# A change to a kernel

A Trainium2 kernel in raw Bass. Each change is traced through the code before it is run; then its result is given, and at the end why.

## The inputs

From the reference program:

~~~python
D_MODEL = 1024
BATCH = 1
SEQ = 1024
DEPTH = 2
CHUNK = 64
Q_BLOCK = 128
EPS = 1e-6
A_HEADS = D_MODEL // 128
A_HEAD_DIM = 64
A_V_DIM = 2 * A_HEAD_DIM
B_HEAD_DIM = 64
B_Q_HEADS = D_MODEL // B_HEAD_DIM
B_KV_HEADS = 4
B_GROUP = B_Q_HEADS // B_KV_HEADS
WINDOW = 128
WINDOW_CHUNKS = WINDOW // CHUNK
D_FF = 4 * D_MODEL
N_A = (DEPTH + 1) // 2
N_B = DEPTH - N_A
kernel_name = "yoco_diffattn_swa_sink_alibi_trunk"
_drawn_inputs = setup_inputs
def setup_inputs(seed: int = 0) -> dict:
    key = jax.random.key(seed)
    ks = jax.random.split(key, 24)
    f32 = jnp.float32
    res_scale = (2.0 * DEPTH) ** -0.5
    def nrm(k, shape, scale):
        return jax.random.normal(k, shape, f32) * scale
    def gain(k, shape):
        return 1.0 + 0.05 * jax.random.normal(k, shape, f32)
    a_qkv_out = 2 * A_HEADS * 2 * A_HEAD_DIM + A_HEADS * A_V_DIM
    return {
        "x": jax.random.normal(ks[0], (BATCH, SEQ, D_MODEL), f32),
        "attn_norm_g": gain(ks[1], (DEPTH, D_MODEL)),
        "mlp_norm_g": gain(ks[2], (DEPTH, D_MODEL)),
        "a_w_qkv": nrm(ks[3], (N_A, D_MODEL, a_qkv_out), D_MODEL ** -0.5),
        "a_q_norm_g": gain(ks[4], (N_A, A_HEAD_DIM)),
        "a_k_norm_g": gain(ks[5], (N_A, A_HEAD_DIM)),
        "a_lambda_q1": nrm(ks[6], (N_A, A_HEAD_DIM), 0.1),
        "a_lambda_k1": nrm(ks[7], (N_A, A_HEAD_DIM), 0.1),
        "a_lambda_q2": nrm(ks[8], (N_A, A_HEAD_DIM), 0.1),
        "a_lambda_k2": nrm(ks[9], (N_A, A_HEAD_DIM), 0.1),
        "a_subln_g": gain(ks[10], (N_A, A_V_DIM)),
        "a_w_o": nrm(ks[11], (N_A, A_HEADS * A_V_DIM, D_MODEL), (A_HEADS * A_V_DIM) ** -0.5 * res_scale),
        "kv_norm_g": gain(ks[12], (D_MODEL,)),
        "w_kv": nrm(ks[13], (D_MODEL, 2 * B_KV_HEADS * B_HEAD_DIM), D_MODEL ** -0.5),
        "kv_k_norm_g": gain(ks[14], (B_HEAD_DIM,)),
        "b_w_q": nrm(ks[15], (N_B, D_MODEL, B_Q_HEADS * B_HEAD_DIM), D_MODEL ** -0.5),
        "b_q_norm_g": gain(ks[16], (N_B, B_HEAD_DIM)),
        "b_sinks": nrm(ks[17], (N_B, B_Q_HEADS), 1.0),
        "b_w_o": nrm(ks[18], (N_B, B_Q_HEADS * B_HEAD_DIM, D_MODEL), (B_Q_HEADS * B_HEAD_DIM) ** -0.5 * res_scale),
        "mlp_w_up": nrm(ks[19], (DEPTH, D_MODEL, D_FF), D_MODEL ** -0.5),
        "mlp_w_down": nrm(ks[20], (DEPTH, D_FF, D_MODEL), D_FF ** -0.5 * res_scale),
    }
def setup_inputs(seed=0):
    import zlib
    import numpy as np
    out = dict(_drawn_inputs(seed))
    spreads = {}
    factors = {'a_q_norm_g': 3.183,
     'a_k_norm_g': 2.784,
     'a_lambda_q1': 5.37,
     'a_lambda_k2': 8.0,
     'kv_norm_g': 7.11,
     'kv_k_norm_g': 8.0,
     'b_q_norm_g': 8.0,
     'b_sinks': 8.0}
    for name, (base, spread) in spreads.items():
        noise = np.random.default_rng([zlib.crc32(name.encode()), seed]).standard_normal(out[name].shape)
        drawn = base * np.exp(spread * noise) if base else spread * noise
        out[name] = __import__('jax').numpy.asarray(drawn.astype(out[name].dtype))
    for name, factor in factors.items():
        out[name] = (out[name] * factor).astype(out[name].dtype)
    return out
~~~

## The kernel

This version passes the check below. Parts that the changes do not touch are left out, as marked.

~~~python
from contextlib import ExitStack
import concourse.bass as bass
import numpy as np
from concourse import mybir
ALU = mybir.AluOpType
ACT = mybir.ActivationFunctionType
F32 = mybir.dt.float32
F32R = mybir.dt.float32r
I32 = mybir.dt.int32
AX_X = mybir.AxisListType.X
P = 128
D = 1024
S = 1024
KC = D // P
NB = S // P
HALF = S // 2
NH = D // P
# ... lines 18 to 20 left out
CH = 64
# ... lines 22 to 25 left out
NP = 2 * NU
# ... lines 27 to 36 left out
O_STEP = 4
# ... lines 38 to 40 left out
def plan_a(first_use, attn, tail, qkv):
    uses = {}
    n = first_use
    for s in range(NB):
        if (s == 0 and tail) or (s > 0 and attn):
# ... lines 46 to 53 stand in the diff
                uses["o", i] = n
                n += 1
    return uses, n
def plan_b(first0, first1, steps, has_lag):
    uses = {}
# ... lines 59 to 88 left out
def trunk(nc, io):
    ctx = ExitStack()
    with ctx:
        def sb(name, shape, dt=F32, scope=ctx):
            return scope.enter_context(nc.sbuf_tensor(name, shape, dt))
        def sem(name):
            return ctx.enter_context(nc.semaphore(name))
# ... lines 96 to 164 left out
        a_hi = sb("a_hi", [P, KC, S], F32R)
        a_lo = sb("a_lo", [P, KC, S], F32R)
# ... lines 167 to 221 left out
        oT = xT
        head_out = [oT[:, KC - 1, :].rearrange("p (b n) -> p b n", n=P), oraw[:, :, :]]
# ... lines 224 to 230 left out
        const_in, made, made2, made3 = sem("const_in"), sem("made"), sem("made2"), sem("made3")
        small_mm, sinks_done, lam_exp = sem("small_mm"), sem("sinks_done"), sem("lam_exp")
        x_half_in = [sem(f"x_half_in{i}") for i in range(2)]
        x_tr, x_hi_done, x_staged, x_bank_free = sem("x_tr"), sem("x_hi_done"), sem("x_staged"), sem("x_bank_free")
# ... lines 235 to 251 stand in the diff
        x_sq, ss_added, x_summed = sem("x_sq"), sem("ss_added"), sem("x_summed")
        wo_half = sem("wo_half")
        x_parked = [sem(f"x_parked{i}") for i in range(2)]
        op_hi, op_split = sem("op_hi"), sem("op_split")
# ... lines 256 to 277 left out
        def chunk_of(t, c, half):
            cols = slice(HALF * half, HALF * (half + 1))
            if isinstance(c, int):
                return t[:, c, cols]
            return t[:, bass.ds(c, 1), cols].rearrange("p a n -> p (a n)")
        def one(t, c):
            return t[:, c:c + 1] if isinstance(c, int) else t[:, bass.ds(c, 1)]
# ... lines 285 to 296 left out
        def uses_a(h, attn, tail, qkv):
            if isinstance(h, int) and h == -1:
                k = 18
            elif isinstance(h, int) and h == 0:
                k = 3
            else:
                k = -1
            plan, _ = plan_a(k, attn, tail, qkv)
            return {key: (n % 2, h * 9 + n // 2, h * 18 + n) for key, n in plan.items()}
# ... lines 306 to 330 left out
        FINAL = ((0, 0, "P2"), (1, 1, "P5"), (1, 0, "P4"), (0, 1, "P3"))
        def rsqrt_guess(dve, out, vec, n):
            v, sh = vec[:, 0:n], chain_s[:, 0:n]
            dve.drain()
            dve.tensor_scalar(sh, v.bitcast(I32), 1, None, ALU.logical_shift_right)
            dve.drain()
            return dve.tensor_scalar(out.bitcast(I32), sh, -1.0, float(0x5F3759DF), ALU.mult, ALU.add)
        def rsqrt_steps(eng, out, vec, t, n):
            v, t, half_v = vec[:, 0:n], t[:, 0, 0:n], t[:, 1, 0:n]
            for i in range(3):
                if i:
                    eng.drain()
# ... lines 343 to 345 left out
                eng.drain()
                eng.tensor_tensor(t, t, half_v, ALU.mult)
                eng.drain()
                eng.tensor_scalar(t, t, 1.5, None, ALU.add)
                eng.drain()
# ... lines 351 to 358 left out
        def wa_rows(part, pair, even):
            if even and pair == 0:
                return wa_even[:, part, :, :]
            return (wa_hi, wa_lo)[part][:, 2 * pair:2 * pair + 2, :]
        def qkv_bank(h, s):
            return pv if isinstance(h, int) and h < 0 and s % 2 == 0 else proj
        def score_cols(j, lo):
            first = HALF * (j % 2) + 256 * (j // 2)
            return score[0][:, first + lo:first + 256]
        def uses_b(g, lag, proj_on, which):
            if isinstance(g, int) and g == 0:
                plan, _ = plan_b(0, 0, list(which), False)
                return plan
            plan, _ = plan_b(-2, -2, list(which), True)
# ... lines 373 to 376 left out
        def _(sp):
# ... lines 378 to 394 left out
            def load_wa(hq, i):
                for t in range(3):
                    sp.dma_start(wa_raw[i][:, :, t, :],
                                 wqkv[:, 2 * i:2 * i + 2, t, bass.ds(hq * P, P)]).then_inc(wa_in[i], 16)
# ... lines 399 to 407 left out
            with sp.Fori(1, NH) as hq:
                for i in range(4):
                    sp.wait_ge(wa_lo_done, hq * 4 + (i - 3))
# ... lines 411 to 413 left out
            def segment(seg):
# ... lines 415 to 434 left out
                if seg == 0:
                    sp.wait_ge(qkv_ready, NH * NB)
# ... lines 437 to 445 left out
                sp.wait_ge(o_split, KC * seg + 5)
# ... lines 447 to 449 left out
                sp.wait_ge(o_split, KC * (seg + 1))
# ... lines 451 to 478 left out
                def store_out(m):
                    p, t = divmod(m, 4)
                    i, half, _ = FINAL[t]
# ... lines 482 to 555 left out
        def _(pool):
            pool.memset(ident[:, :], 0.0).then_inc(made, 1)
            pool.memset(ones[:, :], 1.0).then_inc(made, 1)
            for h in range(NH):
                pool.memset(slopes[:, h:h + 1], float(np.float32(2.0 ** (-8.0 * (h + 1) / NH))))
                pool.memset(k_gain[:, h:h + 1], float(np.float32(2.0 ** (8.0 * (h + 1) / NH))))
            for h in range(16):
                pool.memset(slopes[:, NH + h:NH + h + 1], float(np.float32(2.0 ** (-8.0 * (h + 1) / 16))))
# ... lines 564 to 566 left out
            def neg_distance(dist, junk, n, base, masks):
                for t, sign in ((dist, 1), (junk, -1)):
                    pool.iota(t, [[-sign, n]], base=sign * base, channel_multiplier=sign,
                              allow_small_or_imprecise_dtypes=True)
                    pool.drain()
                    pool.affine_select(out=t, in_=t, compare_op=ALU.is_ge, fill=0.0, base=-sign * base,
                                       pattern=[[sign, n]], channel_multiplier=-sign)
                pool.drain()
                pool.tensor_tensor(dist, dist, junk, ALU.add)
                for rows, cols in masks:
                    pool.drain()
                    last = pool.memset(dist[rows, cols], MASK)
                return last
            neg_distance(dist_a[:, :], p0[1][:, :], S, S - P, [(slice(0, CH), slice(S - CH, S))]).then_inc(made3, 1)
            def split_early(seg):
# ... lines 582 to 597 stand in the diff
            def head(h, par, attn, tail, qkv, more):
                for s in range(NB):
                    if s % 2 == 1 and qkv:
                        pool.wait_ge(qk_rstd, h * 4 + 4 + s // 2 + 1)
# ... lines 602 to 613 left out
            pool.wait_ge(qkv_ready, NH * NB)
            split_early(0)
            pool.wait_ge(o_rstd, NH)
# ... lines 617 to 620 left out
            def segment(seg):
# ... lines 622 to 624 left out
                def add_square(square, half, before):
                    pool.wait_ge(ss_added, before)
                    sh = ss[:, HALF * half:HALF * (half + 1)]
                    pool.tensor_tensor(sh, sh, square, ALU.add).then_inc(ss_added, 1)
                def minus(out, x, y):
                    return pool.tensor_tensor(out, x, y, ALU.subtract)
# ... lines 631 to 635 left out
                def sum_weights(n, part):
                    before = 4 * (NP * seg + n)
                    if part == 0:
# ... lines 639 to 643 left out
                        pool.wait_ge(wq_summed, before + 1)
                        minus(w_full(n, "S3"), quarter(n, 0, 0), quarter(n, 1, 0)).then_inc(wq_summed, 1)
                        minus(w_full(n, "S2"), w_full(n, "S1"), quarter(n, 0, 0)).then_inc(wq_summed, 1)
                    else:
                        pool.wait_ge(wop_split, products(seg, n, "A12"))
                        pool.wait_ge(wq_summed, before + 3)
# ... lines 650 to 696 left out
            pool.drain()
# ... lines 698 to 706 left out
            def group(g, lag):
# ... lines 708 to 717 left out
                for s in range(NB):
                    if s == 1:
                        if lag:
                            pool.wait_ge(sb_max, g * NB)
                        for j in range(GRP):
                            pool.tensor_tensor(bias_b[:, j, :], dist_b[:, :],
                                               one(slopes, g * GRP + (NH + j)).to_broadcast([P, 256]), ALU.mult)\
# ... lines 725 to 733 left out
        def _(act):
            def copy(out, in_, scale=1.0):
                return nc.scalar.activation(out, in_, ACT.Copy, scale=scale)
            act.wait_ge(gain_in, 16)
            for n in range(2 * KC):
# ... lines 739 to 741 left out
                copy(a_hi[:, c, HALF * half:HALF * (half + 1)], ps, gains[:, 0, c:c + 1]).then_inc(x_hi_done, 1)
                if n >= 4:
                    act.wait_ge(x_stored[n % 4], 16 * (n // 4))
                copy(x_stage[n % 4][:, :], ps).then_inc(x_staged, 1)
            def split_panel(panel, use, slot):
                act.wait_ge(w_in[slot], use * 16 + 16)
                if not isinstance(panel, int) or panel >= 2:
                    act.wait_ge(panel_half, panel * 2 - 2)
                copy(w_hi[slot], w_raw[slot]).then_inc(w_hi_done, 1)
            def wa_split(hq, even, first=0, end=4):
# ... lines 752 to 758 stand in the diff
                         wa_raw[i][:, :, :, :].rearrange("p k t n -> p (k t n)")).then_inc(wa_hi_done, 1)
            def exps(h, s, par, i):
                keys = P * (s + 1)
                act.wait_ge(nm_ready, h * NB + s + 1)
# ... lines 763 to 767 left out
            def high_wT(uses, s):
                for i in range(2):
                    if ("lag", s, i) in uses:
                        b, _, n = uses["lag", s, i]
# ... lines 772 to 774 left out
                        copy(wT_hi[:, 4 * i:4 * i + cols // P, :].rearrange("p a n -> p (a n)"),
                             trb[b][:, 0:cols]).then_inc(wT_hi_done, 1)
            def high_pair(uses, h, s, par):
                b, _, n = uses["pair", s]
                kp, cols = pair_of(s, par)
                act.wait_ge(tr_ready, n + 1)
                copy(qT_hi[:, cols], trb[b][:, 0:256])
                copy(kT_hi[kp][:, cols], trb[b][:, 256:512], one(k_gain, h if s == 1 else h + 1)).then_inc(pair_hi, 1)
# ... lines 783 to 805 stand in the diff
                    t = h * NB + s
                    high_wT(uses, s)
                    if attn:
                        exps(h, s, par, 0)
                    squares = tail if s == 1 else attn and s in (3, 5)
                    if squares:
                        act.wait_ge(red_done, t + NB)
                        if s == 1:
# ... lines 814 to 822 stand in the diff
                    urgent = attn and s in (5, 7)
# ... lines 824 to 830 stand in the diff
                        act.wait_ge(red_done, t + NB)
                    act.wait_ge(qkv_copied, t + NB + 1)
                    nc.scalar.activation(sq_a[:, :], qk2[:, s % 4, :], ACT.Square).then_inc(sq_done, 1)
                    if ("pair", s) in uses and not urgent:
                        high_pair(uses, h, s, par)
                    if s == 2 and more:
                        wa_split(h + 2, par == 0, 0, 1)
                    if s == O_STEP and tail:
                        evac_o(uses, h - 1)
            def evac_o(uses, h):
                for i in range(2):
                    b, _, n = uses["o", i]
                    act.wait_ge(tr_ready, n + 1)
                    copy(chunk_of(oT, h, i), trb[b][:, :], gsub[:, 0:1]).then_inc(tr_free[b], 1)
            def square_outputs(count, par, b):
                act.wait_ge(pv_free, count)
                for i in range(2):
                    last = nc.scalar.activation(sq_a[:, P * i:P * (i + 1)], head_out[par][:, b + i, :], ACT.Square,
                                                accum_out=oss[:, b + i:b + i + 1])
                last.then_inc(o_squared, 1)
            wa_split(0, True)
# ... lines 852 to 858 left out
            for i in range(2):
                b, _, n = last_uses["lag", 0, i]
                act.wait_ge(tr_ready, n + 1)
                copy(wT_hi[:, 4 * i:4 * i + 4, :].rearrange("p a n -> p (a n)"), trb[b][:, :]).then_inc(wT_hi_done, 1)
            square_outputs(NH * 4, 1, NB - 2)
            evac_o(last_uses, NH - 1)
            def wb_split(job, gain):
                act.wait_ge(wb_in, job * 16 + 16)
                if not isinstance(job, int) or job > 0:
                    act.wait_ge(pb_ready, job * NB)
                for k in range(KC):
                    copy(wb_hi[:, k, :], wb_raw[:, k, :], gains[:, gain, k:k + 1]).then_inc(wb_hi_done, 1)
            def segment(seg):
# ... lines 872 to 875 left out
                def op_of_weights(k):
# ... lines 877 to 883 left out
                    elif k < 3:
                        act.wait_ge(o_split, KC * (seg + 1))
                    else:
                        act.wait_ge(panel_half, 2 * KC * (seg + 1))
                    copy(w_part(kind, 0).rearrange("p (k n) -> p k n", n=P), w_full(n, kind)).then_inc(wop_hi, 1)
                def unit_hi(u, slot):
# ... lines 890 to 899 left out
                    copy(x_part(slot, u, 0), quad[u % 2][:, slot, :]).then_inc(op_hi, 1)
# ... lines 901 to 911 left out
                for c in range(EARLY[seg], KC):
                    if seg == 0:
                        act.wait_ge(tr_free[0], 72)
                        act.wait_ge(tr_free[1], 72)
                    else:
                        act.wait_ge(ot_free, 32)
                    copy(a_hi[:, c, :], oT[:, c, :]).then_inc(o_split_hi, 1)
# ... lines 919 to 941 left out
                def up_read(n, m):
# ... lines 943 to 951 left out
                    (relu(out, x_bank(n)) if m == 3 else copy(out, x_bank(n))).then_inc(u_copied, 1)
# ... lines 953 to 963 left out
                def refill_hi(s, h):
                    act.wait_ge(raw_in[h], 16 * (SLICES * seg + s + 1))
                    copy(refill_place(h, 0), refill_place(h, 1).bitcast(F32)).then_inc(op_hi, 1)
# ... lines 967 to 973 left out
                def last_hi(n, t):
# ... lines 975 to 978 left out
                    copy(b_hi[:, 2 * (n % 4) + i, cols], xT[:, 2 * (n % 4) + i, cols]).then_inc(b_hi_done, 1)
                def store_out(m):
# ... lines 981 to 983 left out
                    copy(ss[:, HALF * (m % 2):HALF * (m % 2 + 1)], (proj, pv)[m % 2][:, :]).then_inc(out_staged, 1)
# ... lines 985 to 1023 left out
            def raw_and_squares(n, dst, red):
# ... lines 1025 to 1029 left out
                copy(dst, rows).then_inc(pb_free, 1)
# ... lines 1031 to 1041 left out
            def steps(g, lag, proj_on, which, more=True):
                uses = uses_b(g, lag, proj_on, which)
                for s in which:
# ... lines 1045 to 1049 left out
                    for b in range(2):
                        if ("p", s, b) in uses:
                            act.wait_ge(bm_ready[b], uses["p", s, b] + 1)
                            copy(wTb_hi[:, b, :], trb[b][:, :]).then_inc(bm_hi[b], 1)
# ... lines 1054 to 1057 left out
                    if (s >= 1 or lag) and (proj_on or s == 0):
                        par, lo = (s - 1) % 2, (P if s == 1 else CH)
# ... lines 1060 to 1064 left out
                    if s >= 3 or lag:
# ... lines 1066 to 1069 left out
                        copy(dst, score[1][:, HALF:HALF + 256].rearrange("p (a n) -> p a n", a=2)).then_inc(ot_free, 1)
# ... lines 1071 to 1088 left out
        def _(dve):
# ... lines 1090 to 1095 left out
            for n in range(2 * KC):
# ... lines 1097 to 1102 left out
                if c % 2 == 0:
                    b = n // 2
                    dve.wait_ge(x_half_in[half], 64)
                    if n:
                        dve.drain()
# ... lines 1108 to 1110 left out
            def row_factors():
                dve.drain()
                nc.vector.tensor_scalar(chain_v[:, 0:NB], msq[:, :], 1.0 / D, EPS, ALU.mult, ALU.add)
                rsqrt_guess(dve, row_r[:, :], chain_v, NB)
                dve.drain()
                rsqrt_steps(dve, row_r[:, :], chain_v, chain_t, NB)
                return nc.vector.tensor_scalar(msq[:, :], chain_v[:, 0:NB], EPS, None, ALU.mult)
            def wa_split(hq, even, first=0, end=4):
                for i in range(first, end):
                    dve.wait_ge(wa_hi_done, hq * 4 + i + 1)
                    low(wa_rows(1, i, even).rearrange("p k n -> p (k n)"),
                        wa_raw[i][:, :, :, :].rearrange("p k t n -> p (k t n)"),
                        wa_rows(0, i, even).rearrange("p k n -> p (k n)")).then_inc(wa_lo_done, 1)
            wa_split(0, True)
# ... lines 1125 to 1133 left out
            dve.drain()
# ... lines 1135 to 1137 left out
            dve.drain()
            dve.wait_ge(lam_exp, 1)
            nc.vector.tensor_copy(sinks[:, :], proj[:, 16:32])
            nc.vector.tensor_tensor(neg_lam[:, :], lam_e[:, 1:2], lam_e[:, 0:1], ALU.subtract)
            dve.drain()
            nc.vector.tensor_scalar(neg_lam[:, :], neg_lam[:, :], -LAM0, None, ALU.add)
            dve.drain().then_inc(row_stats, 1)
            def split_panel(panel, use, slot):
                dve.wait_ge(w_hi_done, panel + 1)
                low(w_lo[slot], w_raw[slot], w_hi[slot]).then_inc(w_lo_done, 1)
            def head(h, par, attn, tail, qkv, more):
                uses = uses_a(h, attn, tail, qkv)
                for s in range(NB):
# ... lines 1151 to 1156 stand in the diff
                    if attn and s == 0:
                        maxima(h, s, 0)
                    if s % 2 and ("lag", s - 1, 0) in uses:
                        take_outputs(t - 2, 1 - par if s == 1 else par, (s - 3) % NB)
                    if s and attn:
# ... lines 1162 to 1173 stand in the diff
                        .then_inc(qkv_free, 1)
                    if not attn:
                        row_sums(h, s)
# ... lines 1177 to 1183 stand in the diff
                m = stat_m[:, 4 * (s % 2):4 * (s % 2) + 4]
                nc.vector.tensor_reduce(m, sq_a[:, :].rearrange("p (a d) -> p a d", d=HD), AX_X, ALU.add)\
                    .then_inc(red_done, 1)
                if s % 2 == 0 and (not isinstance(h, int) or h >= 0 or s >= 4):
                    dve.wait_ge(qk_normed, hq * 4 + s // 2 - 1)
                dve.wait_ge(red_done, t + NB + 1)
                nc.vector.tensor_scalar(chain_q[s // 2 % 2][:, 4 * (s % 2):4 * (s % 2) + 4], m, 1.0 / HD, msq[:, s:s + 1],
                                        ALU.mult, ALU.add)
                if s % 2:
                    rsqrt_guess(dve, rstd_qk[s // 2 % 2][:, :], chain_q[s // 2 % 2], 8).then_inc(qk_rstd, 1)
            def maxima(h, s, i):
                t, keys = h * NB + s, P * (s + 1)
                for c, p in ((0, p0[s % 2]), (1, p1s[i])):
                    if c and isinstance(h, int) and h == NH - 1 and s:
                        dve.wait_ge(mixed, t - 1)
                    elif c and (not isinstance(h, int) or h or s):
# ... lines 1200 to 1209 left out
            def mix(h, s, par, i):
                keys = P * (s + 1)
                dve.wait_ge(exp_done, (h * NB + s) * 2 + 2)
                nc.vector.reciprocal(rcp_a[:, :], ssum[par][:, 1, s:s + 1])
                dve.drain()
                nc.vector.scalar_tensor_tensor(out=coef_a[:, :], in0=ssum[par][:, 0, s:s + 1],
                                               scalar=neg_lam[:, 0:1], in1=rcp_a[:, :],
                                               op0=ALU.mult, op1=ALU.mult)
                dve.drain()
                p = p0[s % 2][:, 0:keys]
                nc.vector.scalar_tensor_tensor(out=p, in0=p1s[i][:, 0:keys], scalar=coef_a[:, 0:1], in1=p,
                                               op0=ALU.mult, op1=ALU.add).then_inc(mixed, 1)
            def low_pair(uses, h, s, par):
                b, _, n = uses["pair", s]
                kp, cols = pair_of(s, par)
                dve.wait_ge(pair_hi, h * 4 + 4 + s // 2)
                low(kT_lo[kp][:, cols], trb[b][:, 256:512], kT_hi[kp][:, cols], one(k_gain, h if s == 1 else h + 1))\
                    .then_inc(kT_done, 1)
                low(qT_lo[:, cols], trb[b][:, 0:256], qT_hi[:, cols]).then_inc(tr_free[b], 1)
            def last_head():
                h, par = NH - 1, 1
                uses = uses_a(h, True, True, False)
                maxima(h, 0, 0)
# ... lines 1233 to 1250 stand in the diff
                def view(w):
                    return w[:, 4 * i:4 * i + cols // P, :].rearrange("p a n -> p (a n)")
                dve.wait_ge(wT_hi_done, wt + 1)
                low(view(wT_lo), trb[b][:, 0:cols], view(wT_hi)).then_inc(tr_free[b], 1)
            def take_outputs(t, par, b):
                dve.wait_ge(pv_ready, t + 1)
                nc.vector.tensor_reduce(head_out[par][:, b:b + 2, :],
                                        pv[:, :].rearrange("p (b t n) -> p b n t", b=2, t=2), AX_X, ALU.add)\
                    .then_inc(pv_free, 1)
            def o_factors(done, par):
                dve.wait_ge(o_squared, done * 4)
                s0 = ssum[par][:, 0, :]
                nc.vector.tensor_tensor(s0sq[:, :], s0, s0, ALU.mult)
                nc.vector.tensor_scalar(chain_o[:, :], oss[:, :], 1.0 / P, None, ALU.mult)
                dve.drain()
                nc.vector.scalar_tensor_tensor(out=chain_o[:, :], in0=s0sq[:, :], scalar=EPS,
                                               in1=chain_o[:, :], op0=ALU.mult, op1=ALU.add)
                rsqrt_guess(dve, rstd_o[:, :], chain_o, NB).then_inc(o_rstd, 1)
            def wt_use(h, s, i):
                block_s = (s - 1) % NB
                before = sum(lag_banks(x) for x in range(block_s))
                return (h - 1 if s == 0 else h) * 12 + before + i
            dve.wait_ge(made3, 1)
            run_heads(dve, head, last_head)
            for i in range(2):
                low_wT(last_uses["lag", 0, i], i, NB - 1, wt_use(NH, 0, i))
            take_outputs(NH * NB - 1, 1, NB - 2)
            o_factors(NH, 1)
# ... lines 1279 to 1283 left out
            def segment(seg):
                def add(out, a, b):
                    return nc.vector.tensor_tensor(out, a, b, ALU.add)
                def minus(out, a, b):
                    return nc.vector.tensor_tensor(out, a, b, ALU.subtract)
# ... lines 1289 to 1305 left out
                dve.wait_ge(o_split, seg * KC + EARLY[seg])
                for c in range(EARLY[seg], KC):
                    dve.wait_ge(o_split_hi, seg * (KC - EARLY[0]) + c - EARLY[seg] + 1)
                    low(a_lo[:, c, :], oT[:, c, :], a_hi[:, c, :]).then_inc(o_split, 1)
# ... lines 1310 to 1326 left out
                def factors():
                    dve.wait_ge(ss_sum, 2 * seg + 1)
                    nc.vector.tensor_scalar(msq[:, :], proj[:, 0:NB], 1.0 / D, EPS, ALU.mult, ALU.add)
                    dve.drain()
                    nc.vector.reciprocal(row_r2[:, :], msq[:, :])
                    dve.drain()
# ... lines 1333 to 1350 left out
                def up_sums(n, part):
                    q = quad[n % 2]
                    dve.drain()
                    if part == 0:
                        minus(q[:, T1, :], q[:, 4, :], q[:, 0, :]).then_inc(u_summed, 1)
                        minus(q[:, 4, :], q[:, 6, :], q[:, 4, :]).then_inc(u_summed, 1)
                        dve.drain()
# ... lines 1358 to 1376 left out
                def last_lo(n, t):
                    i, half, _ = FINAL[t]
# ... lines 1379 to 1430 left out
            for s in range(NB):
# ... lines 1432 to 1434 left out
                if s == 3:
                    row_factors()
                    dve.drain().then_inc(row_stats, 1)
# ... lines 1438 to 1447 left out
            def steps(g, lag, proj_on, which, more=True):
                uses = uses_b(g, lag, proj_on, which)
                for s in which:
# ... lines 1451 to 1461 left out
                    if prev:
                        lo = P if s == 1 else CH
# ... lines 1464 to 1473 left out
                        dve.drain().then_inc(sb_max, 1)
                        sk = sinks[:, bass.ds(g_p * GRP, GRP)]
                        nc.vector.tensor_tensor(mx_b[:, :], mx_b[:, :], sk, ALU.max)
                        dve.drain()
# ... lines 1478 to 1484 left out
                    if (s >= 2 or lag) and (proj_on or s < 2):
# ... lines 1486 to 1488 left out
                        dve.drain()
                        nc.vector.reciprocal(rc_b[:, :], den_b[:, :])
                        dve.drain()
# ... lines 1492 to 1495 left out
                        dve.drain()
# ... lines 1497 to 1515 left out
        def _(pe):
            def mm(out, a, b, start, stop, **kw):
                return nc.tensor.matmul(out, a, b, start=start, stop=stop, **kw)
            def three(out, a, b, start, stop, **kw):
                mm(out, a[0], b[0], start, False, **kw)
                mm(out, a[0], b[1], False, False, **kw)
                return mm(out, a[1], b[0], False, stop, **kw)
# ... lines 1523 to 1537 left out
            def bank_for(b, before):
                if not isinstance(before, int) or before > 0:
                    pe.wait_ge(tr_free[b], before)
            def transpose_weights(uses, s, block_s, tw):
                pe.wait_ge(mixed, tw + 1)
                for i in range(lag_banks(block_s)):
                    b, before, n = uses["lag", s, i]
                    bank_for(b, before)
                    for kc in range(4 * i, min(4 * i + 4, block_s + 1)):
                        last = nc.tensor.transpose(trb[b][:, P * (kc - 4 * i):P * (kc - 4 * i + 1)],
                                                   p0[block_s % 2][:, P * kc:P * (kc + 1)], ident[:, :])
                    last.then_inc(tr_ready, 1)
            def values(uses, s, block_s, done, vp):
                for i in range(lag_banks(block_s)):
                    b, before, _ = uses["lag", s, i]
                    pe.wait_ge(tr_free[b], before + 1)
                if block_s % 2 == 0 and (not isinstance(done, int) or done > 0):
                    pe.wait_ge(pv_free, done)
                at = 2 * P * (block_s % 2)
                for kc in range(block_s + 1):
# ... lines 1558 to 1563 stand in the diff
                for i in range(2):
                    b, before, _ = uses["o", i]
                    bank_for(b, before)
                    for s in range(4):
                        last = nc.tensor.transpose(trb[b][:, P * s:P * (s + 1)], head_out[par][:, 4 * i + s, :], ident[:, :])
                    last.then_inc(tr_ready, 1)
            def scores(h, s, par):
                t = h * NB + s
                if s % 2 == 0:
                    pe.wait_ge(kT_done, h * 4 + s // 2 + 1)
                if not isinstance(h, int) or h or s:
                    pe.wait_ge(score_max, t * 2)
                q = slice(P * s, P * (s + 1))
                for k0 in range(0, P * (s + 1), HALF):
                    k1 = min(k0 + HALF, P * (s + 1))
                    for i, (qT, kT) in enumerate(((qT_hi, kT_hi), (qT_hi, kT_lo), (qT_lo, kT_hi))):
                        for c in range(2):
                            rows = slice(HD * c, HD * (c + 1))
                            last = mm(score[c][:, k0:k1], qT[rows, q], kT[par][rows, k0:k1], i == 0, i == 2)
                            if i == 2 and k1 == P * (s + 1):
                                last.then_inc(scores_ready, 1)
            def transpose_pair(uses, h, s):
                b, before, _ = uses["pair", s]
                pe.wait_ge(qk_normed, h * 4 + 4 + s // 2)
                bank_for(b, before)
                for i in range(4):
                    last = nc.tensor.transpose(trb[b][:, P * i:P * (i + 1)],
                                               qk2[:, (s - 3) % 4 + i % 2, P * (i // 2):P * (i // 2 + 1)],
                                               ident[:, :])
                last.then_inc(tr_ready, 1)
            def last_head():
# ... lines 1595 to 1611 stand in the diff
                        scores(h, s, par)
                    lag = ("lag", s, 0) in uses
                    if lag:
                        transpose_weights(uses, s, (s - 1) % NB, t - 1)
                    if qkv:
                        if not isinstance(h, int) or h >= 0:
                            pe.wait_ge(qkv_free, t + NB)
                        elif s >= 2:
# ... lines 1620 to 1632 stand in the diff
                    if ("pair", s) in uses:
                        transpose_pair(uses, h, s)
                    if s == O_STEP and tail:
                        transpose_outputs(uses, h, 1 - par)
                    if lag:
                        values(uses, s, (s - 1) % NB, h * 4 + (s - 1) // 2, par if s else 1 - par)
            def panel_products(slot, x_hi, x_lo, k):
# ... lines 1640 to 1642 left out
                if k == KC - 1:
                    for i in range(2):
                        three(out[i], (w_h, w_l), xs[i], False, True).then_inc(panel_half, 1)
# ... lines 1646 to 1653 left out
            transpose_weights(last_uses, 0, NB - 1, NH * NB - 1)
            values(last_uses, 0, NB - 1, NH * 4 - 1, 1)
            pe.wait_ge(score_max, 2 * NH * NB)
            for slot in range(2):
                pe.wait_ge(w_lo_done, slot + 1)
                for k in range(EARLY[0]):
                    pe.wait_ge(o_split, k + 1)
                    panel_products(slot, a_hi, a_lo, k)
                if slot == 0:
                    transpose_outputs(last_uses, NH, 1)
            def segment(seg):
                for i in range(KC):
# ... lines 1666 to 1668 left out
                    for k in range(EARLY[0] if seg == 0 and i < 2 else 0, KC):
                        pe.wait_ge(o_split, seg * KC + k + 1)
                        last = panel_products(i % 2, a_hi, a_lo, k)
# ... lines 1672 to 1745 left out
            def project(job, s, between=None):
# ... lines 1747 to 1751 left out
                for k in range(KC):
# ... lines 1753 to 1758 left out
                    tok = slice(P * s, P * (s + 1))
# ... lines 1760 to 1773 left out
            def steps(g, lag, proj_on, which, more=True):
                uses = uses_b(g, lag, proj_on, which)
                for s in which:
# ... lines 1777 to 1786 left out
                    def transpose_both():
                        if prev:
                            transpose_q()
                        if (s >= 2 or lag) and (proj_on or s < 2):
                            pe.wait_ge(expb_done, t - 1)
                            for b in range(2):
                                if ("p", s, b) not in uses:
                                    continue
                                before = uses["p", s, b]
                                if not isinstance(before, int) or before > 0:
                                    pe.wait_ge(bm_free[b], before)
# ... lines 1798 to 1805 left out
                    if prev:
# ... lines 1807 to 1813 left out
                        lo = P if blk == 0 else CH
# ... lines 1815 to 1846 left out
                    if ("k", 0) in uses and s == 0:
                        pe.wait_ge(kn_ready, g * 2 + 2)
                        for b in range(2):
                            before = uses["k", b]
                            if not isinstance(before, int) or before > 0:
                                pe.wait_ge(bm_free[b], before)
# ... lines 1853 to 1882 left out
~~~

## The check

Each version is built for the chip and then run in the instruction-level simulator with its race detector on. The run must end, and the outputs must be finite and agree with the reference within bounds. A version can fail by a data race, a semaphore race, a deadlock, NaN or inf, wrong values, a read of memory that it has not written, or a refusal by the build. The simulator fills memory that was never written with NaN and refuses most reads of bytes that still belong to an earlier tile.

## Change 1, to the kernel above

~~~diff
--- before.py
+++ after.py
@@ -46,8 +46,11 @@
             for i in range(lag_banks((s - 1) % NB)):
                 uses["lag", s, i] = n
                 n += 1
-        if s % 2 == 1 and (attn if s == 1 else qkv):
+        if s % 2 == 1 and (attn if s == 1 else qkv) and (qkv or not attn):
             uses["pair", s] = n
+            n += 1
+        if s == 3 and attn and not qkv:
+            uses["pair", 1] = n
             n += 1
         if s == O_STEP and tail:
             for i in range(2):
@@ -235,17 +238,17 @@
         x_stored = [sem(f"x_stored{i}") for i in range(4)]
         row_stats, gain_in = sem("row_stats"), sem("gain_in")
         wa_in = [sem(f"wa_in{i}") for i in range(4)]
-        wa_hi_done, wa_lo_done = sem("wa_hi_done"), sem("wa_lo_done")
+        wa_hi_done, wa_lo_done, wa_read = sem("wa_hi_done"), sem("wa_lo_done"), sem("wa_read")
         qkv_ready, qkv_free, qkv_copied, sq_done, red_done = (
             sem("qkv_ready"), sem("qkv_free"), sem("qkv_copied"), sem("sq_done"), sem("red_done"))
         qk_rstd, qk_normed, pair_hi, kT_done = sem("qk_rstd"), sem("qk_normed"), sem("pair_hi"), sem("kT_done")
         scores_ready, score_max, nm_ready, exp_done, mixed = (
             sem("scores_ready"), sem("score_max"), sem("nm_ready"), sem("exp_done"), sem("mixed"))
         tr_ready, tr_free = sem("tr_ready"), [sem(f"tr_free{i}") for i in range(2)]
-        wT_hi_done, pv_ready, pv_free, o_squared = (
-            sem("wT_hi_done"), sem("pv_ready"), sem("pv_free"), sem("o_squared"))
+        wT_hi_done, pv_ready, pv_free, o_squared, v_first_read = (
+            sem("wT_hi_done"), sem("pv_ready"), sem("pv_free"), sem("o_squared"), sem("v_first_read"))
         o_rstd, o_normed = sem("o_rstd"), sem("o_normed")
-        o_split_hi, o_split = sem("o_split_hi"), sem("o_split")
+        o_split_hi, o_split, o_early_hi = sem("o_split_hi"), sem("o_split"), sem("o_early_hi")
         w_in = [sem(f"w_in{i}") for i in range(2)]
         w_hi_done, w_lo_done, panel_half = sem("w_hi_done"), sem("w_lo_done"), sem("panel_half")
         quad_in, xs_ready, h_ready = [sem(f"quad_in{i}") for i in range(2)], sem("xs_ready"), sem("h_ready")
@@ -582,16 +585,15 @@
                 hi, lo = a_hi, a_lo
                 for c in range(EARLY[seg]):
                     if seg == 0:
-                        uses = uses_a(c + 1, True, True, True)
-                        for i in range(2):
-                            b, before, _ = uses["o", i]
-                            pool.wait_ge(tr_free[b], before + 1)
+                        pool.wait_ge(o_early_hi, c + 1)
                     else:
                         pool.wait_ge(ot_free, NB * (c // 2 + 1))
-                    pool.tensor_copy(hi[:, c, :], oT[:, c, :])
-                    pool.drain()
-                    pool.tensor_tensor(lo[:, c, :], oT[:, c, :], hi[:, c, :].bitcast(F32), ALU.subtract)\
-                        .then_inc(o_split, 1)
+                        pool.tensor_copy(hi[:, c, :], oT[:, c, :])
+                        pool.drain()
+                    for half in range(2):
+                        last = pool.tensor_tensor(chunk_of(lo, c, half), chunk_of(oT, c, half),
+                                                  chunk_of(hi, c, half).bitcast(F32), ALU.subtract)
+                    last.then_inc(o_split, 1)
             def norm_steps(out, vec, n):
                 rsqrt_steps(pool, out, vec, chain_p, n)
                 pool.drain()
@@ -752,7 +754,9 @@
                 for i in range(first, end):
                     if i == 0 and (not isinstance(hq, int) or hq > 1):
                         act.wait_ge(qkv_ready, (hq - 1) * NB)
-                    if i == max(first, 1) and (not isinstance(hq, int) or hq > 0):
+                    if isinstance(hq, int) and hq == 1 and i in (1, 2):
+                        act.wait_ge(wa_read, i)
+                    elif i == max(first, 1) and (not isinstance(hq, int) or hq > 0):
                         act.wait_ge(qkv_ready, hq * NB)
                     act.wait_ge(wa_in[i], hq * 48 + 48)
                     copy(wa_rows(0, i, even).rearrange("p k n -> p (k n)"),
@@ -783,23 +787,34 @@
             def last_head():
                 h, par = NH - 1, 1
                 uses = uses_a(h, True, True, False)
+                act.wait_ge(qkv_ready, NH * NB)
                 exps(h, 0, par, 0)
                 for s in range(NB):
                     high_wT(uses, s)
+                    if s == 3:
+                        high_pair(uses, h, 1, par)
+                    if s == 4:
+                        evac_o(uses, h - 1)
+                    if s == 1:
+                        act.wait_ge(red_done, NH * NB)
+                        square_outputs(h * 4 - 1, 1 - par, 4)
+                        act.drain()
+                        square_outputs(h * 4, 1 - par, 6)
+                    if s in (6, 7):
+                        split_panel(s - 6, 0, s - 6)
+                    if 2 <= s:
+                        high_early(s - 2)
                     if s + 1 < NB:
                         exps(h, s + 1, par, (s + 1) % 2)
-                    if s % 2:
-                        act.wait_ge(red_done, NH * NB)
-                        if s == 1:
-                            square_outputs(h * 4 - 1, 1 - par, 4)
-                            act.drain()
-                        square_outputs(h * 4 + s // 2, 1 - par if s == 1 else par, (s - 3) % NB)
-                    if s == 1:
-                        high_pair(uses, h, s, par)
-                    if s == O_STEP:
-                        evac_o(uses, h - 1)
-                    if s in (3, 5):
-                        split_panel(s // 4, 0, s // 4)
+                    if s in (3, 5, 7):
+                        square_outputs(h * 4 + s // 2, par, s - 3)
+                high_early(NB - 2)
+            def high_early(c):
+                uses = uses_a(c + 1, True, True, c + 1 < NH - 1)
+                for i in range(2):
+                    b, before, _ = uses["o", i]
+                    act.wait_ge(tr_free[b], before + 1)
+                copy(a_hi[:, c, :], oT[:, c, :]).then_inc(o_early_hi, 1)
             def head(h, par, attn, tail, qkv, more):
                 uses = uses_a(h, attn, tail, qkv)
                 for s in range(NB):
@@ -814,9 +829,11 @@
                             square_outputs(h * 4 - 1, 1 - par, 4)
                             act.drain()
                         square_outputs(h * 4 + s // 2, 1 - par if s == 1 else par, (s - 3) % NB)
+                    if s == NB - 2 and more and not attn:
+                        wa_split(h + 2, par == 0, 1, 3)
                     act.wait_ge(qkv_ready, t + NB + 1)
                     if s == 0 and tail:
-                        act.wait_ge(pv_ready, h * NB)
+                        act.wait_ge(v_first_read, h)
                     rows = qkv_bank(h, s)
                     copy(v_parts[1 - par][:, s, 0, :], rows[:, 256:384], row_r[:, s:s + 1])
                     copy(qk2[:, s % 4, :], rows[:, 0:256]).then_inc(qkv_copied, 1)
@@ -824,7 +841,7 @@
                     if urgent:
                         high_pair(uses, h, s, par)
                     if s == NB - 1 and more:
-                        wa_split(h + 2, par == 0, 1, 4)
+                        wa_split(h + 2, par == 0, 1 if attn else 3, 4)
                     if squares:
                         act.drain()
                     if not isinstance(h, int) or h >= 0 or s:
@@ -1151,6 +1168,8 @@
                     t = h * NB + s
                     if attn and s:
                         maxima(h, s, 0)
+                        if s == O_STEP and ("pair", s - 1) in uses:
+                            low_pair(uses, h, s - 1, par)
                     for i in range(2):
                         if ("lag", s, i) in uses:
                             low_wT(uses["lag", s, i], i, (s - 1) % NB, wt_use(h, s, i))
@@ -1162,12 +1181,14 @@
                         row_sums(h, s - 1)
                     elif tail:
                         row_sums(h - 1, NB - 1)
-                    if s in (2, 4) and ("pair", s - 1) in uses and attn:
-                        low_pair(uses, h, s - 1, par)
+                    if s == 2 and ("pair", 1) in uses and attn:
+                        low_pair(uses, h, 1, par)
                     if s == 2 and tail:
                         o_factors(h, 1 - par)
                     if attn:
                         mix(h, s, par, 0)
+                    if s == NB - 2 and more and not attn:
+                        wa_split(h + 2, par == 0, 1, 3)
                     dve.wait_ge(qkv_copied, t + NB + 1)
                     low(v_parts[1 - par][:, s, 1, :], qkv_bank(h, s)[:, 256:384], v_parts[1 - par][:, s, 0, :],
                         row_r[:, s:s + 1])\
@@ -1177,7 +1198,7 @@
                     if ("pair", s) in uses and (s in (5, 7) or not attn):
                         low_pair(uses, h, s, par)
                     if s in (2, NB - 1) and more:
-                        wa_split(h + 2, par == 0, *((0, 1) if s == 2 else (1, 4)))
+                        wa_split(h + 2, par == 0, *((0, 1) if s == 2 else (1 if attn else 3, 4)))
             def row_sums(h, s):
                 t, hq = h * NB + s, h + 1
                 dve.wait_ge(sq_done, t + NB + 1)
@@ -1233,18 +1254,19 @@
                 for s in range(NB):
                     for i in range(lag_banks((s - 1) % NB)):
                         low_wT(uses["lag", s, i], i, (s - 1) % NB, wt_use(h, s, i))
+                    if s == 0:
+                        row_sums(h - 1, NB - 1)
+                    if s == 2:
+                        o_factors(h, 1 - par)
+                    if s in (6, 7):
+                        split_panel(s - 6, 0, s - 6)
+                    mix(h, s, par, s % 2)
                     if s + 1 < NB:
                         maxima(h, s + 1, (s + 1) % 2)
-                    if s == 0:
-                        row_sums(h - 1, NB - 1)
-                    mix(h, s, par, s % 2)
-                    if s == 1:
-                        low_pair(uses, h, s, par)
-                        o_factors(h, 1 - par)
                     if s % 2 == 0:
                         take_outputs(h * NB + s - 1, 1 - par if s == 0 else par, (s - 2) % NB)
-                    if s in (3, 5):
-                        split_panel(s // 4, 0, s // 4)
+                    if s == 3:
+                        low_pair(uses, h, 1, par)
             def low_wT(use, i, block_s, wt):
                 b, _, n = use
                 cols = P * (min(4 * i + 4, block_s + 1) - 4 * i)
@@ -1558,6 +1580,8 @@
                     v = v_parts[vp][:, kc, :, :].rearrange("p a n -> p (a n)")
                     mm(pv[:, at:at + 2 * P], wT_hi[:, kc, :], v, kc == 0, False)
                     last = mm(pv[:, at:at + 2 * P], wT_lo[:, kc, :], v, False, kc == block_s)
+                    if kc == 0 and block_s == NB - 1:
+                        last.then_inc(v_first_read, 1)
                 last.then_inc(pv_ready, 1)
             def transpose_outputs(uses, done, par):
                 pe.wait_ge(o_normed, done)
@@ -1595,17 +1619,21 @@
                 h, par = NH - 1, 1
                 uses = uses_a(h, True, True, False)
                 scores(h, 0, par)
-                for s in range(NB):
-                    transpose_weights(uses, s, (s - 1) % NB, h * NB + s - 1)
-                    if s + 1 < NB:
-                        scores(h, s + 1, par)
-                    if s == 1:
-                        transpose_pair(uses, h, s)
-                    if s == O_STEP:
+                transpose_weights(uses, 0, NB - 1, h * NB - 1)
+                scores(h, 1, par)
+                values(uses, 0, NB - 1, h * 4 - 1, 1 - par)
+                for s in range(NB - 1):
+                    transpose_weights(uses, s + 1, s, h * NB + s)
+                    if s + 2 < NB:
+                        scores(h, s + 2, par)
+                    values(uses, s + 1, s, h * 4 + s // 2, par)
+                    if s == 2:
+                        transpose_pair(uses, h, 1)
+                    if s == 3:
                         transpose_outputs(uses, h, 1 - par)
-                    values(uses, s, (s - 1) % NB, h * 4 + (s - 1) // 2, par if s else 1 - par)
             def head(h, par, attn, tail, qkv, more):
                 uses = uses_a(h, attn, tail, qkv)
+                last_two = None
                 for s in range(NB):
                     t = h * NB + s
                     if attn:
@@ -1620,13 +1648,26 @@
                             pe.wait_ge(qkv_free, s - 1)
                         elif s == 1:
                             pe.wait_ge(row_stats, 1)
-                        for k in range(KC):
+                        def chunk(k, s):
+                            tok = slice(P * s, P * (s + 1))
+                            return three(qkv_bank(h, s)[:, 0:384], (a_hi[:, k, tok], a_lo[:, k, tok]),
+                                         tuple(wa_rows(part, k // 2, par == 1)[:, k % 2, :] for part in range(2)),
+                                         k == 0, k == KC - 1)
+                        two = isinstance(h, int) and h < 0 and s == NB - 2
+                        for k in range(KC if not isinstance(h, int) or h >= 0 or s < NB - 1 else 0):
                             if s == 0 and k % 2 == 0:
                                 pe.wait_ge(wa_lo_done, h * 4 + 4 + k // 2 + 1)
-                            tok = slice(P * s, P * (s + 1))
-                            last = three(qkv_bank(h, s)[:, 0:384], (a_hi[:, k, tok], a_lo[:, k, tok]),
-                                         tuple(wa_rows(part, k // 2, par == 1)[:, k % 2, :] for part in range(2)),
-                                         k == 0, k == KC - 1)
+                            last = chunk(k, s)
+                            if two and k == 3:
+                                pe.wait_ge(qkv_free, NB - 2)
+                                for i in range(3):
+                                    chunk(i, s + 1)
+                            if two and k >= 3:
+                                last_two = chunk(k, s + 1)
+                                if k in (3, 5):
+                                    last_two.then_inc(wa_read, 1)
+                        if isinstance(h, int) and h < 0 and s == NB - 1:
+                            last = last_two
                         last.then_inc(qkv_ready, 1)
                         if isinstance(h, int) and h < 0 and s == 0:
                             small_products()
~~~

### Trace

1. Hunks in order.
- `plan_a`: for attn without qkv, "pair",1 moves from s=1 to s=3, after lag 3.
- New semaphores `wa_read`, `v_first_read`, `o_early_hi`.
- Pool `split_early(0)`: ACT now makes `a_hi`; Pool subtracts in halves.
- ACT/DVE `wa_split` for hq=1: parts 1 and 2 move to s=6 of head -1.
- ACT, DVE and PE `last_head` are reordered.
- ACT's wait `pv_ready, h*NB` becomes `v_first_read, h`.
- DVE's low_pair for pair 3 moves ahead of low_wT.
- PE `head(-1)` interleaves blocks 6 and 7 in `pv` and `proj`.

2. Does the transpose numbering still agree? A full head has 12 lags, 4 pairs and 2 o, so 18. The last head starts at n=-1: lag0 -1,0; lag1 1; lag2 2; lag3 3; pair 4; lag4 5; o 6,7; lag5 8,9; lag6 10,11; lag7 12,13. That is 15 entries as before, so the following uses do not shift, and the total of 144 matches `tr_free[...], 72`. PE issues TW0, TW1, TW2, TW3, pair (s=2), TW4, outputs (s=3), TW5 onward, which is the plan's order.

3. `split_early(0)`. ACT's `high_early(c)` waits for both o banks of head c+1; for c=6 the flag `c + 1 < NH - 1` is False, so it picks n=6,7, which is the last head's real plan. Chunk 6 is written by `evac_o(uses, h - 1)` at s=4, before high_early(6). `a_hi` was still read by QKV matmuls; `act.wait_ge(qkv_ready, NH * NB)` now stands first in ACT's last_head. Pool keeps its own qkv_ready wait for `a_lo`. Pool reads `a_hi` and `oT` after `o_early_hi`, and PE reads `a_hi` through `o_split`, so the order is transitive. The value of EARLY is left out; ACT supplies seven increments, and the eighth chunk comes only from the last head, after this loop. In seg 1 the copy and drain remain. Each half is an ordinary fp32 subtraction on SBUF, legal for Pool; a core finishes its first half before its second, so the last increment covers both.

4. PE head(-1), s=6. It waits qkv_free≥5, then issues chunks 0..3 of block 6 in `pv`. At k=3 it waits qkv_free≥6 (block 5 has left `proj`), then issues chunks 0,1,2 and 3 of block 7. Each bank sees one start at k=0, so no zero region is cleared by the other group. `chunk(7,6)` gets qkv_ready 7. At s=7 the range is empty and `last = last_two`, so `chunk(7,7)` gets qkv_ready 8. The k=3 and k=5 instructions carry wa_read; the k=7 one does not, so no instruction carries two increments from this.

5. Can weights be overwritten early? Head -1 reads even rows: pair 0 in `wa_even`, pair 1 in `wa_hi[:,2:4]`, pair 2 in `[4:6]`. hq=1 part 1 overwrites [2:4] after wa_read≥1, at chunk(3,7), by which time chunks 2 and 3 of both blocks are over; the Trainium skill's TensorE page states that matmuls complete in program order. Part 2 waits for chunk(5,7). Part 3 comes with first=3, so `i == max(first, 1)` waits for qkv_ready 8. DVE's low parts follow wa_hi_done 6, 7, 8, in ACT's order.

6. Deadlock there? ACT at s=6 blocks on wa_read before reading block 6. PE needs only qkv_free 6, which DVE gives at s=5 after ACT's qkv_copied 6, already past. PE's pair 5 transposition precedes, and needs only blocks 2 and 3 normed. SP's load for hq=1, i=2 needs wa_lo_done 3, met long before. No cycle. qk2 slots 2 and 3, overwritten at s=6 and 7, were transposed at s=5, before both qkv_ready increments.

7. `v_first_read`. ACT at (h, s=0) writes `v_parts[1-par][:,0,0,:]`. PE's values of block 7 of head h-1 reads chunks 0..7 of that buffer; the increment is on the wT_lo matmul at kc=0, the second and final reader of chunk 0. The count is h after head h-1, since it fires once per head. DVE's low half follows qkv_copied. Chunk 1 is written at s=1 after a qkv_ready whose matmuls are issued after that values call, so chunks 1..7 are covered by PE order. qk2 slot 0 at s=0 was transposed at s=7 of the previous head, also earlier in PE order.

8. low_pair for pair 3 at s=4: it waits on pair_hi 4h+5, which ACT gives at s=3 after PE's s=3 transpose. Nothing at s=4 is needed. It writes qT_lo blocks 0 and 1 and the other kT parity; scores(h,0) and (h,1) are over. Closed.

9. last_head, h=7, for cycles.
- First: PE scores0, TW0 (mixed 56), scores1 (score_max 114 from maxima0). ACT exps0, high lag0. DVE low lag0, row_sums, mix0, maxima1, take(55), giving pv_free 28. values of block 7 needs 27, given at head 6's s=7. TW1 needs mixed 57, from mix0.
- s=1: ACT's squares want 27, 28 and red_done 64; 27 is given at head 6's s=7, 28 and red_done 64 by DVE s=0.
- s=2: o_factors wants o_squared 28, given at ACT s=1. Take(57) gives 29.
- s=3: DVE's low lag3, mix3, maxima4, then low_pair waits on pair_hi 32. PE's pair follows values(3), which needs low lag3 and pv_free 29. ACT high_pair follows high lag3. Open path.
- s=4: transpose_outputs needs o_normed 7 from Pool after o_factors; bank 0's previous use, n=4, is freed by low_pair. scores6 needs kT_done 32, given by low_pair.
- s=6, 7: split_panel on ACT precedes DVE's; mix6, maxima7, exps7, high lag7, mix7 chain forward. Square 31 needs take(61) at DVE s=6.
The Pool lines for the last normings are left out; nothing printed places them after split_early.

10. Reuse hazards in the new order. p0[(s+1)%2] is rewritten by maxima(s+1) after low_wT of lag s, which implies block s-1 was transposed. p1s needs mixed 56+s for maxima(s+1), already met by mix(s-1). sq_a: row_sums' read ends at red_done 64, waited once, and no later DVE read exists. oss[0:2] is rewritten by ACT's square 29 after exps4, whose nm_ready follows DVE's o_factors read and its drains. wT_hi is rewritten after a tr_ready that PE raises after the previous values. o_squared totals 26+2+3+1=32, as `o_factors(NH, 1)` wants.

11. Forecast: no fault found on the printed lines. The riskiest access is ACT's early write to v_parts chunk 0 under `v_first_read`, closed by the increment on the second kc=0 matmul; next is the weight overwrite, closed by wa_read on chunk(3,7) and chunk(5,7). Remaining doubt lies in hidden guards of maxima and of Pool. The version is expected to pass.

Verdict before the run: it passes the check (chance of passing: 82 in 100).

### Result

The version passed the check. It also gave the right result on a Trainium2 chip.

## Why change 1 passed

A near version deadlocked:

~~~text
DeadlockException: Deadlock detected!
simulate(): machine quiescent with 22 timeline(s) still parked — deadlock:
  core 0 I-16772: parked on SemWait { wait: SyncWait { sync_type: semaphore, id: 142, ant_name: Some("tr_free1"), wait_mode: sem_ge_imm, wait_value: Some(65), wait_reg: None }, receive_overhead_ns: 12 }
  core 0 I-1879: parked on SemWait { wait: SyncWait { sync_type: semaphore, id: 152, ant_name: Some("o_early_hi"), wait_mode: sem_ge_imm, wait_value: Some(2), wait_reg: None }, receive_overhead_ns: 35 }
[cut]
~~~

From that version to this one:

~~~diff
--- before.py
+++ after.py
@@ -791,9 +791,9 @@
                 exps(h, 0, par, 0)
                 for s in range(NB):
+                    high_wT(uses, s)
                     if s == 3:
                         high_pair(uses, h, 1, par)
                     if s == 4:
                         evac_o(uses, h - 1)
-                    high_wT(uses, s)
                     if s == 1:
                         act.wait_ge(red_done, NH * NB)
~~~

The easiest place to break is ACT's `last_head` at s=3. PE's new order there is `transpose_weights(uses, 3, 2, ...)`, `scores(h, 4, par)`, `values(uses, 3, 2, ...)`, and only then `transpose_pair(uses, h, 1)`. `values` waits for DVE's `low_wT` of lag 3, which waits on `wT_hi_done`, which ACT's `high_wT(uses, 3)` gives. This version runs `high_wT(uses, s)` first, so the chain opens before `high_pair` waits on the pair's `tr_ready`.

The near version put `high_pair` first. ACT then waits for a transpose that PE issues only after `values`, while `values` needs ACT's later copy. The message fits: lag 3 has n=3, so its bank is 1, `before` is 7·9+1=64, and `pe.wait_ge(tr_free[b], before + 1)` is `tr_free1` ≥ 65. Pool's wait for `o_early_hi` ≥ 2 fits as well, since `high_early(1)` comes later in ACT's s=3. ACT's own parked line is cut, so its place is inferred from the code.

`evac_o` at s=4 had the same inversion against `values(uses, 4, 3, ...)`; the near run stopped before reaching it.

The deciding rule comes from the code: each engine's waits are met in its program order, and the order across engines must have no cycle.

The trace in hindsight. Step 9 decided it: "ACT high_pair follows high lag3" is the ordering that the near version lacked, and its 29, 32, 114 and 31 recount correctly. Two details of step 9 are wrong, neither of which changes the verdict. It says that `values` of block 7 needs `pv_free` 27, but `values` waits on `pv_free` only for an even block, so 27 is waited for at block 6. It also says that nothing printed places the last normings after `split_early`, but `pool.wait_ge(o_rstd, NH)` is printed after `split_early(0)`, so whatever waits on the final head's factors stands after it. The `o_normed` 7 that PE's `last_head` needs must come from the left-out lines before it. Step 11 ranked the `v_parts` write and the weight overwrite as riskiest, while the near run points to the `last_head` order; the first two are closed by printed lines.

Step 8's "qT_lo blocks 0 and 1" rests on `pair_of`, whose body is left out. Step 3 rests on the unseen EARLY, and step 9's o_normed path on unseen Pool lines. The simulator pass settles these doubts for the simulator, and the correct result on the chip is separate evidence there.

To carry over. When transposes and their consumers are reordered on PE, list for each trip the PE wait that stands before each transpose, and check that the ACT or DVE work feeding that wait precedes their own wait for the transpose.
